# A change to a kernel

A Trainium2 kernel in raw Bass. Each change is traced through the code before it is run; then its result is given, and at the end why.

## The inputs

From the reference program:

~~~python
D_MODEL = 2048
BATCH = 1
SEQ = 256
DEPTH = 1
N_META = 16
BLOCK = 128
PAD = BLOCK - N_META
EPS = 1e-6
NEG = -1e30
FOX_HEADS = 8
FOX_HEAD_DIM = D_MODEL // 16
FOX_WIDTH = FOX_HEADS * FOX_HEAD_DIM
CONV_CH = D_MODEL // 2
CONV_K = 3
GLA_HEADS = 4
GLA_DK = D_MODEL // 16
GLA_DV = D_MODEL // 8
GLA_RANK = 16
GLA_TAU = 16.0
D_FF = D_MODEL * 11 // 4
MLP_CONV_K = 3
SPLIT_SIZES = (FOX_WIDTH, FOX_WIDTH, FOX_WIDTH, FOX_HEADS,
               CONV_CH, CONV_CH, CONV_CH,
               GLA_HEADS * GLA_DK, GLA_HEADS * GLA_DK, GLA_HEADS * GLA_DV, GLA_HEADS * GLA_DV, GLA_RANK,
               D_MODEL, D_MODEL, D_MODEL)
N_IN = sum(SPLIT_SIZES)
SPLIT_POINTS = tuple(sum(SPLIT_SIZES[:i + 1]) for i in range(len(SPLIT_SIZES) - 1))
FOX_F_START = 3 * FOX_WIDTH
kernel_name = 'hybrid_fox_shortconv_gla_block'
_drawn_inputs = setup_inputs
def setup_inputs(seed: int = 0) -> dict:
    key = jax.random.key(seed)
    ks = jax.random.split(key, 20)
    def nrm(k, shape, scale):
        return jax.random.normal(k, shape, jnp.float32) * scale
    w_in = nrm(ks[3], (DEPTH, D_MODEL, N_IN), D_MODEL ** -0.5)
    w_in = w_in.at[:, :, FOX_F_START:FOX_F_START + FOX_HEADS].multiply(0.1)
    return {
        'x': nrm(ks[0], (BATCH, SEQ, D_MODEL), 1.0),
        'meta_tokens': nrm(ks[1], (N_META, D_MODEL), 1.0),
        'norm1_g': 1.0 + nrm(ks[2], (DEPTH, D_MODEL), 0.1),
        'w_in': w_in,
        'fox_b_f': 3.0 + nrm(ks[4], (DEPTH, FOX_HEADS), 0.1),
        'gate_b': nrm(ks[5], (DEPTH, 3 * D_MODEL), 0.01),
        'conv_w': nrm(ks[6], (DEPTH, CONV_K, CONV_CH), CONV_K ** -0.5),
        'gla_w_g2': nrm(ks[7], (DEPTH, GLA_RANK, GLA_HEADS * GLA_DK), GLA_RANK ** -0.5),
        'gla_b_g': nrm(ks[8], (DEPTH, GLA_HEADS * GLA_DK), 0.1),
        'gla_norm_g': 1.0 + nrm(ks[9], (DEPTH, GLA_HEADS * GLA_DV), 0.1),
        'w_a_o': nrm(ks[10], (DEPTH, FOX_WIDTH, D_MODEL), FOX_WIDTH ** -0.5),
        'w_b_o': nrm(ks[11], (DEPTH, CONV_CH, D_MODEL), CONV_CH ** -0.5),
        'w_c_o': nrm(ks[12], (DEPTH, GLA_HEADS * GLA_DV, D_MODEL), (GLA_HEADS * GLA_DV) ** -0.5),
        'w_o': nrm(ks[13], (DEPTH, D_MODEL, D_MODEL), D_MODEL ** -0.5),
        'norm2_g': 1.0 + nrm(ks[14], (DEPTH, D_MODEL), 0.1),
        'w_up': nrm(ks[15], (DEPTH, D_MODEL, 2 * D_FF), D_MODEL ** -0.5),
        'mlp_conv_w': nrm(ks[16], (DEPTH, MLP_CONV_K, 2 * D_FF), MLP_CONV_K ** -0.5),
        'w_down': nrm(ks[17], (DEPTH, D_FF, D_MODEL), D_FF ** -0.5),
        'final_norm_g': 1.0 + nrm(ks[18], (D_MODEL,), 0.1),
    }
def setup_inputs(seed=0):
    import zlib
    import numpy as np
    out = dict(_drawn_inputs(seed))
    spreads = {}
    factors = {'fox_b_f': 50.656, 'gate_b': 24.155, 'gla_b_g': 4.522}
    for name, (base, spread) in spreads.items():
        noise = np.random.default_rng([zlib.crc32(name.encode()), seed]).standard_normal(out[name].shape)
        drawn = base * np.exp(spread * noise) if base else spread * noise
        out[name] = __import__('jax').numpy.asarray(drawn.astype(out[name].dtype))
    for name, factor in factors.items():
        out[name] = (out[name] * factor).astype(out[name].dtype)
    return out
~~~

## The kernel

This version passes the check below. Parts that the changes do not touch are left out, as marked.

~~~python
from contextlib import ExitStack
import concourse.bass as bass
from concourse import mybir
ALU = mybir.AluOpType
ACT = mybir.ActivationFunctionType
F32 = mybir.dt.float32
F32R = mybir.dt.float32r
AX_X = mybir.AxisListType.X
P = 128
EPS = 1e-6
NEG = -1e30
SLOTS = 4
LOOK = 3
KJ = 4
COLS = 256
DCOLS = 512
class Phase:
    def __init__(self, prev, trips, segments, double=()):
# ... lines 19 to 22 left out
        last = min(segments[-1], prev.segments[-1]) if prev else SLOTS
# ... lines 24 to 40 left out
def hybrid_layer(nc, x, meta_tokens, norm1_g, w_in, fox_b_f, gate_b, conv_w, gla_w_g2, gla_b_g,
                 gla_norm_g, w_a_o, w_b_o, w_c_o, w_o, norm2_g, w_up, mlp_conv_w, w_down,
                 final_norm_g, out):
    _, SEQ, D = x.shape
    META = meta_tokens.shape[0]
    T = META + SEQ
    KT = D // P
    FH = fox_b_f.shape[1]
    CONV_K, CH = conv_w.shape[1:]
    FW = w_a_o.shape[1]
    RANK, GK = gla_w_g2.shape[1:]
    GH = GK // P
# ... lines 53 to 56 left out
    Q0 = META - (CONV_K - 1)
    NQ = T - Q0
    QM = META - Q0
    C0 = Q0 - (CONV_K - 1)
    NC = T - C0
# ... lines 62 to 81 left out
    NWC, XC = 32, 256
    BR = Phase(None, GH, [4] * 9, double=(3,))
# ... lines 84 to 86 left out
    DN = Phase(UP, D // DCOLS // 2, [4] * 11)
    DK = KJ * COLS // DCOLS
    DQ = FT // DK
    BR_SET, BR_PER = (0, 0), (4, 4)
    SCQ, MXQ = 12, 24
    FS = T // 2
    NCV = CONV_K * CH // P
    GT_SET = tuple(BR_SET[s] + BR.trips * BR_PER[s] for s in range(2))
# ... lines 95 to 97 left out
    with ExitStack() as ctx:
        def sem(name):
            return ctx.enter_context(nc.semaphore(name))
        keep = ExitStack()
        def sb(name, shape, dt=F32, scope=None):
# ... lines 103 to 108 stand in the diff
        hi = sb("hi", [P, SLOTS, KJ * COLS], F32R)
        lo = sb("lo", [P, SLOTS, KJ * COLS], F32R)
        hT = sb("hT", [P, KT, T])
        par = sb("par", [P, 2 * KT + 3 * KT + 8 + GH])
        cvw = sb("cvw", [P, CONV_K, CH // P])
        mcw = sb("mcw", [P, CONV_K, 2 * FT])
        N2, GB, GN, BG = KT, 2 * KT, 5 * KT, 5 * KT + 8
        NPAR = BG + GH
        ones_r = sb("ones_r", [32 + FH, P], F32R)
        ident = sb("ident", [P, P])
# ... lines 119 to 128 left out
        bf = sb("bf", [FH, 1])
# ... lines 130 to 132 left out
        pro = ExitStack()
        xa = sb("xa", [P, XC], F32, pro)
        xb = sb("xb", [P, 2, D], F32, pro)
        prow = sb("prow", [P, 5, P], F32, pro)
        nw = sb("nw", [P, KT, NWC], F32, pro)
        nws = sb("nws", [P, KT, NWC], F32, pro)
        wg2 = sb("wg2", [P, GK], F32, pro)
        fsel = sb("fsel", [P, FH], F32, pro)
        msel = sb("msel", [P, META], F32, pro)
        diag = sb("diag", [P, T], F32, pro)
        nrw = sb("nrw", [P, T], F32, pro)
        fmin = sb("fmin", [FH, T], F32, pro)
# ... lines 145 to 152 stand in the diff
        bo_h = sb("bo_h", [P, 3, BKT, NQ], F32R, br_out)
        bo_l = sb("bo_l", [P, 3, BKT, NQ], F32R, br_out)
        brt = ExitStack()
        ball = sb("ball", [P, GH, T], F32, brt)
        crow = sb("crow", [FH, T], F32, brt)
        ctok = sb("ctok", [P, 2, FH], F32, brt)
        ctok0 = sb("ctok0", [QM, FH], F32, brt)
# ... lines 160 to 188 left out
        cc, ch = fv[:, :, 0:NC], fk[:, :, 0:NC]
# ... lines 190 to 223 left out
        NG = D // DCOLS
# ... lines 225 to 233 left out
        set_free = [sem("set0_free"), sem("set1_free")]
        vec = sem("vec")
        x_in = [sem(f"x_in{c}") for c in range(4)]
        xa_in, xa_ps, xa_copied, wg2_in = sem("xa_in"), sem("xa_ps"), sem("xa_copied"), sem("wg2_in")
        g1_in, g1_ps, g1_ok = sem("g1_in"), sem("g1_ps"), sem("g1_ok")
# ... lines 239 to 244 left out
        par_t, par_ok = sem("par_t"), sem("par_ok")
        xt_ps, xt_copied, x_squared = sem("xt_ps"), sem("xt_copied"), sem("x_squared")
        msum_ps, stat_inv, stat_root, diag_ready, rs1_ps, rs1_ready = (
            sem(n) for n in ("msum_ps", "stat_inv", "stat_root", "diag_ready", "rs1_ps", "rs1_ready"))
        sel_ready = sem("sel_ready")
        xg_hi, xg_lo = sem("xg_hi"), sem("xg_lo")
        narrow_ps, nrw_ready, f_abs = sem("narrow_ps"), sem("nrw_ready"), sem("f_abs")
        z_ps, z_abs, z_min, z_exp, z_log, f_log = (sem(n) for n in ("z_ps", "z_abs", "z_min", "z_exp", "z_log", "f_log"))
# ... lines 253 to 286 left out
        def subs(row):
            return row.rearrange("p (i t) -> p i t", t=SB)
        def chunks(row):
            return row[:, META:T].rearrange("p (c t) -> p c t", c=2)
        wi = w_in[0]
# ... lines 292 to 302 stand in the diff
                    sp.sem_inc(sp_turn, 1)
                s = ph.slot(q)
                sp.dma_start(panel(raw, s), w[k0 * P:(k0 + KJ) * P, bass.ds(col, COLS)].rearrange("(j p) n -> p j n", p=P)
# ... lines 306 to 311 stand in the diff
                    branch_panels(i, p_, col)
                    if i + p_ == 0:
                        for at, src, rows in ((N2, norm2_g[0], KT),
                                              (GB, gate_b[0], 3 * KT), (GN, gla_norm_g[0], 8), (BG, gla_b_g[0], GH)):
                            sp.dma_start(prow[at:at + rows, 0, :], src.rearrange("(a b) -> a b", b=P)).then_inc(par_in, 16)
                        sp.dma_start(prow[0:CONV_K * CH // P, 1, :],
                                     conv_w[0].rearrange("k (a b) -> (k a) b", b=P)).then_inc(par_in, 16)
                        sp.dma_start(bf[:], fox_b_f[0].rearrange("(a b) -> a b", b=1)).then_inc(small_in, 16)
                        sp.wait_ge(g1_ps, 1)
                        for k in range(CONV_K):
                            sp.dma_start(prow[0:2 * FT, 2 + k, :], mlp_conv_w[0, k].rearrange("(a b) -> a b", b=P)).then_inc(par_in, 16)
                for q in range(4):
                    sp.wait_ge(lo_ready, BR.before(i, 12 + q))
# ... lines 325 to 344 left out
            for i in range(DN.trips):
                for q in range(DN.n):
                    sp.wait_ge(lo_ready, DN.before(i, q))
                    k0, g = (q % DQ) * DK, 2 * i + q // DQ
                    if q % DQ == 0:
                        sp.sem_inc(sp_turn, 1)
# ... lines 351 to 353 left out
                    if i == 0 and q == SLOTS:
                        sp.wait_ge(set_free[1], DN_SET[1])
                        sp.dma_start(gf[:].rearrange("p g n -> p (g n)"), final_norm_g.partition_broadcast(P)).then_inc(gf_in, 16)
            for n, (g, b) in enumerate(((0, 0), (1, 0), (NG - 1, 0), (0, 1), (NG - 1, 1))):
                sp.wait_ge(y_scaled, n + 1)
                store(sp, g, b)
            sp.wait_ge(y_out, 2 * NG * 16)
        @block.gpsimd
        def _(pool):
            nc.gpsimd.memset(ident[:], 0.0).then_inc(const_set, 1)
# ... lines 364 to 368 left out
            nc.gpsimd.memset(wg2[:], 0.0).then_inc(narrow_zero, 1)
# ... lines 370 to 397 left out
            nc.gpsimd.dma_start(nw[:, :, 0:FH], wi[:, FOX_F:FOX_F + FH].rearrange("(k p) n -> p k n", p=P)).then_inc(narrow_in, 16)
            nc.gpsimd.dma_start(nw[:, :, FH:FH + RANK],
                                wi[:, GLA_LR:GLA_LR + RANK].rearrange("(k p) n -> p k n", p=P)).then_inc(narrow_in, 16)
            for j in range(4):
                nc.gpsimd.dma_start(wg2[NWC * j + FH:NWC * j + FH + RANK, :], gla_w_g2[0]).then_inc(wg2_in, 16)
            pool.wait_ge(narrow_in, 32)
            pool.wait_ge(g1_ok, 1)
            nc.gpsimd.tensor_tensor(nws[:], nw[:], g1[:].unsqueeze(2).broadcast_to([P, KT, NWC]), ALU.mult).then_inc(narrow_ok, 1)
# ... lines 406 to 411 left out
        def _(act):
            def round_panel(ph, i, q):
                s = ph.slot(q)
                act.wait_ge(landed[s], ph.landed(i, q))
                act.wait_ge(panel_used, ph.before(i, q))
                nc.scalar.copy(hi[:, s, :], raw[:, s, :]).then_inc(hi_ready, 1)
            def pair_done(ph, i, q):
                act.wait_ge(panel_used, ph.panel(i, q) + 1)
            act.sem_inc(hi_ready, SLOTS)
            act.wait_ge(const_set, 3)
# ... lines 422 to 477 stand in the diff
            def mixers(i, q):
                if q == 0:
                    act.wait_ge(b_ready, i + 1)
                    nc.scalar.activation(bh[:], ball[:, bass.ds(i, 1), :].rearrange("p a t -> p (a t)"),
                                         ACT.Copy, scale=1.0 / 16).then_inc(bh_ready, 1)
# ... lines 483 to 487 left out
                if q == 4:
                    act.wait_ge(off_sub, i + 1)
                    nc.scalar.activation(ql[:, :, META:T], ql[:, :, META:T], ACT.Abs)
                    nc.scalar.activation(ql[:, LV - 1, 0:META], ql[:, LV - 1, 0:META], ACT.Abs).then_inc(off_abs, 1)
# ... lines 492 to 495 left out
                if q == 8:
                    act.wait_ge(kd_ps, i + 1)
                    nc.scalar.copy(kdtok0[:], AUX[0][0:META, 0:P])
                    nc.scalar.copy(kdtok[:], AUX[0][:, P:2 * P]).then_inc(kdtok_ready, 1)
                if q == 11:
                    act.wait_ge(gv_ps, i + 1)
                    nc.scalar.copy(gvt[:].rearrange("p c v -> p (c v)"), AUX[2][:, 0:2 * DV])
                    nc.scalar.copy(gvt0[:], AUX[3][0:META, 0:DV]).then_inc(gvt_ready, 1)
                if q == 13:
                    act.wait_ge(st0_ps, i + 1)
                    nc.scalar.copy(state[:, 0, :], AUX[3][:, 0:DV]).then_inc(st0_ready, 1)
# ... lines 507 to 513 left out
                if q == 17:
                    act.wait_ge(vt_ps, i + 1)
                    nc.scalar.copy(vtok[:].rearrange("p c h d -> p (c h d)"), AUX[2])
                    nc.scalar.copy(vtok0[:].rearrange("p h d -> p (h d)"), AUX[1][0:META, 0:2 * P]).then_inc(vtok_ready, 1)
# ... lines 518 to 520 left out
                if q == 21:
                    act.wait_ge(ctok_ps, i + 1)
                    nc.scalar.copy(ctok[:].rearrange("p b h -> p (b h)"), AUX[2][:, 0:2 * FH])
                    nc.scalar.copy(ctok0[:], AUX[2][0:QM, 2 * FH:3 * FH]).then_inc(ctok_copied, 1)
                if q in (22, 23):
                    h = q - 22
                    act.wait_ge(smax_ready, i * 2 + (h + 1))
                    for rows, a, b, t in ((P, 0, T, 0), (P, T, T + META + P, 1), (QM, T + META + P, 432, 2)):
                        ins = nc.scalar.activation(sc[0:rows, h, a:b], sc[0:rows, h, a:b], ACT.Exp,
                                                   bias=nmax[0:rows, h, t:t + 1], accum_out=psum_row[0:rows, h, t:t + 1])
# ... lines 531 to 534 left out
                if q in (26, 28):
# ... lines 536 to 539 left out
                    nc.scalar.copy(pt[:], AUX[0][:, 0:384])
                    nc.scalar.copy(pt0[:], AUX[2][0:META, 0:2 * P + QM]).then_inc(pt_copied, 1)
                if q == 27:
                    act.wait_ge(oc_full, i + 1)
                    nc.scalar.copy(bo_h[:, 2, bass.ds(i * 2, 2), :], sil[:]).then_inc(oc_hi, 1)
                if q == 30:
                    act.wait_ge(pv_ps, i * 2 + 2)
# ... lines 547 to 553 stand in the diff
                        mixers(i, q - SCQ)
                    elif i > 0:
                        mixers(i - 1, q + MXQ)
                    if q == SCQ - 1:
                        act.wait_ge(ob_full, i + 1)
                        nc.scalar.copy(bo_h[:, 1, bass.ds(i * 2, 2), :], cy).then_inc(ob_hi, 1)
            def gate_trip(i, first):
                for q in range(GT.n):
                    round_panel(GT, i, q + LOOK)
# ... lines 563 to 566 left out
                    if q in (3, 7, 11):
                        g = q // 4
                        act.wait_ge(set_free[g % 2], i * 3 + (GT_SET[g % 2] + (1 + g // 2)))
                        for n in range(2):
                            ins = nc.scalar.activation(gate[:, g, n, :], gate[:, g, n, :], ACT.Sigmoid,
                                                       bias=par[:, bass.ds(i * 2 + (GB + g * KT + n), 1)])
                        ins.then_inc(gate_ready, 1)
                    if q == GT.n - 1:
                        act.wait_ge(mix_full, i + 1)
                        nc.scalar.copy(mix_h[:, bass.ds(i * 2, 2), :], mixf[:]).then_inc(mix_hi, 1)
# ... lines 577 to 579 left out
            with act.Fori(0, WO.trips) as i:
                for q in range(WO.n):
                    round_panel(WO, i, q + LOOK)
                    if q % 4 == 3:
                        pair = q // 4
                        act.wait_ge(set_free[pair], i + (WO_SET[pair] + 1))
                        nc.scalar.activation(osqm[:], hT[:, bass.ds(i * 4 + 2 * pair, 2), Q0:T], ACT.Square).then_inc(h2_squared, 1)
# ... lines 587 to 591 left out
            def up_trip(i, first):
                for q in range(UP.n):
# ... lines 594 to 600 left out
                    if q == UP.n - 1:
                        act.wait_ge(act_full, i + 1)
                        nc.scalar.copy(act_h[:, bass.ds(i * 2, 2), :], yu[:]).then_inc(act_hi, 1)
# ... lines 604 to 606 left out
            def down_trip(i):
                for q in range(DN.n):
# ... lines 609 to 618 left out
                    if q % DQ == DQ - 1 and g < NG - 1:
                        for b in range(2):
                            act.wait_ge(set_free[g % 2], DN_SET[g % 2] + 2 * (g // 2) + b + 1)
                            nc.scalar.activation(sq3[:, b, :], ybuf[:, g, b, :], ACT.Square,
                                                 accum_out=ysq[:, b, g:g + 1]).then_inc(y_squared, 1)
            for i in range(DN.trips):
                down_trip(i)
            def square_last(b):
                act.wait_ge(last_sum, b + 1)
                nc.scalar.activation(sq3[:, b, :], ybuf[:, NG - 1, b, :], ACT.Square,
                                     accum_out=ysq[:, b, NG - 1:NG]).then_inc(last_squared, 1)
# ... lines 630 to 649 left out
        def _(dve):
            chain = [0, 0, 0]
            def link(ins):
                chain[2] += 1
                ins.then_inc(vec, 1)
            def linked(i):
                dve.wait_ge(vec, i * chain[1] + (chain[0] + chain[2]))
# ... lines 657 to 665 left out
            def split_panel(ph, i, q):
                s = ph.slot(q)
                dve.wait_ge(hi_ready, ph.panel(i, q) + 1)
                nc.vector.tensor_tensor(lo[:, s, :], raw[:, s, :], hi[:, s, :].bitcast(F32),
                                        ALU.subtract).then_inc(lo_ready, 1)
            def pair_done(ph, i, q):
                dve.wait_ge(panel_used, ph.panel(i, q) + 1)
# ... lines 673 to 681 left out
            def evacuate(dst, ph, i, q, st, n, a=0):
                pair_done(ph, i, q)
                r = rs1[:, a:a + n].unsqueeze(1).broadcast_to([P, 2, n])
                nc.vector.tensor_tensor(dst, pset(st, n), r, ALU.mult).then_inc(set_free[st], 1)
# ... lines 686 to 689 left out
            nc.vector.tensor_reduce(fsel[:], ident[:].rearrange("p (j r) -> p r j", r=NWC)[:, 0:FH, :], AX_X, ALU.add).then_inc(sel_ready, 1)
            nc.vector.tensor_reduce(msel[:], ident[:].rearrange("p (c m) -> p m c", m=META), AX_X, ALU.add).then_inc(sel_ready, 1)
            nc.vector.memset(sst[:], 1.0)
            nc.vector.memset(psum_row[:], 1.0)
            nc.vector.memset(gqk[:, 0, 0:Q0], 0.0)
            link(nc.vector.memset(every[:], 0.0))
            linked(0)
            link(nc.vector.memset(subs(every[:])[:, :, 0:1], 1.0))
            dve.wait_ge(xa_ps, 1)
            for n in range(2):
# ... lines 700 to 734 stand in the diff
                    link(nc.vector.scalar_tensor_tensor(out=sst[:, 4, :], in0=sst[:, 4, :], scalar=-0.5, in1=sst[:, 0, :],
                                                        op0=ALU.mult, op1=ALU.mult))
                    linked(0)
                    link(nc.vector.scalar_tensor_tensor(out=sst[:, 2, :], in0=sst[:, 4, :], scalar=1.5, in1=sst[:, 2, :],
                                                        op0=ALU.add, op1=ALU.mult))
                    linked(0)
                    nc.vector.tensor_scalar(diag[:, 0:META], ident[:, 0:META], sst[:, 2, 2:3], None, ALU.mult)
# ... lines 742 to 764 stand in the diff
                    dve.wait_ge(z_log, 1)
                    for g in range(GH):
                        for a, b in ((0, META), (META, META + P), (META + P, T)):
                            ins = nc.vector.tensor_tensor_scan(ball[:, g, a:b], zall[:, g, a:b], lall[:, g, a:b], 0.0, ALU.add, ALU.subtract)
                        ins.then_inc(b_ready, 1)
# ... lines 770 to 773 left out
            def mixers(i, q):
# ... lines 775 to 777 left out
                if q == 14:
# ... lines 779 to 787 left out
                    nc.vector.tensor_tensor(cst[32:32 + FH], cneg[:], cst[0:FH].bitcast(F32), ALU.subtract).then_inc(cneg_ready, 1)
# ... lines 789 to 804 left out
                if q == 5:
                    dve.wait_ge(set_free[0], i * BR_PER[0] + (BR_SET[0] + 2))
# ... lines 807 to 889 left out
                if q == 24:
# ... lines 891 to 898 left out
                    dve.wait_ge(set_free[1], i * BR_PER[1] + (BR_SET[1] + 4))
# ... lines 900 to 916 left out
                if q == 3:
                    pair_done(BR, i, q + SCQ)
                    nc.vector.tensor_tensor(gqk[:, 1, :], ps[:, 1, 0:T], rs1[:], ALU.mult)
                    nc.vector.scalar_tensor_tensor(out=gqk[:, 0, Q0:T], in0=ps[:, 0, Q0:T], scalar=float(P) ** -0.5, in1=rs1[:, Q0:T],
                                                   op0=ALU.mult, op1=ALU.mult).then_inc(set_free[0], 1)
                if q == 19:
                    pair_done(BR, i, q + SCQ)
                    nc.vector.scalar_tensor_tensor(out=fq[:, :, Q0:T], in0=pset(0, NQ), scalar=float(P) ** -0.5,
                                                   in1=rs1[:, Q0:T].unsqueeze(1).broadcast_to([P, 2, NQ]),
                                                   op0=ALU.mult, op1=ALU.mult).then_inc(set_free[0], 1)
                if q in (7, 11, 15, 23):
# ... lines 928 to 936 stand in the diff
                    link(nc.vector.tensor_tensor(cc, cc, ch, ALU.mult))
                if q == 9:
                    linked(0)
                    for k in range(CONV_K):
                        for n in range(2):
                            tap = cvw[:, k, bass.ds(i * 2 + n, 1)]
                            if k == 0:
                                ins = nc.vector.tensor_scalar(cy[:, n, :], cc[:, n, 0:NQ], tap, None, ALU.mult)
# ... lines 945 to 949 left out
                if q == 10:
                    link(nc.vector.tensor_tensor(cy, cy, rs1[:, Q0:T].unsqueeze(1).broadcast_to([P, 2, NQ]), ALU.mult))
                    linked(0)
                if q == SCQ - 1:
                    pair_done(BR, i, q)
                    nc.vector.tensor_tensor(cy, cy, pset(2, NQ), ALU.mult).then_inc(ob_full, 1)
                    dve.wait_ge(ob_hi, i + 1)
                    nc.vector.tensor_tensor(bo_l[:, 1, bass.ds(i * 2, 2), :], cy,
# ... lines 958 to 964 stand in the diff
                        mixers(i, q - SCQ)
                    elif i > 0:
                        mixers(i - 1, q + MXQ)
                    if q < SCQ:
                        conv_branch(i, q)
            straight_done()
            def gate_trip(i, first):
                if not first:
                    trip(1)
                for q in range(GT.n):
# ... lines 975 to 980 left out
                    if q == 13:
                        dve.wait_ge(gate_ready, i * 3 + 1)
                        pair_done(GT, i, q)
                        nc.vector.tensor_tensor(mixf[:], pset(1, NQ), gate[:, 0], ALU.mult).then_inc(set_free[1], 1)
                    if q == 15:
                        dve.wait_ge(gate_ready, i * 3 + 2)
                        dve.wait_ge(set_free[1], i * 3 + (GT_SET[1] + 2))
                        pair_done(GT, i, q)
                        nc.vector.tensor_tensor(mixt[:], pset(0, NQ), gate[:, 1], ALU.mult).then_inc(set_free[0], 1)
                        dve.wait_ge(gate_ready, i * 3 + 3)
                        dve.wait_ge(set_free[0], i * 3 + (GT_SET[0] + 3))
                        link(nc.vector.tensor_tensor(mixf[:], mixf[:], mixt[:], ALU.add))
                        linked(0 if first else i)
                    if q == 17:
                        pair_done(GT, i, q)
                        nc.vector.tensor_tensor(mixt[:], pset(1, NQ), gate[:, 2], ALU.mult).then_inc(set_free[1], 1)
                        dve.wait_ge(set_free[1], i * 3 + (GT_SET[1] + 3))
                        nc.vector.tensor_tensor(mixf[:], mixf[:], mixt[:], ALU.add).then_inc(mix_full, 1)
# ... lines 999 to 1009 left out
            with dve.Fori(0, WO.trips) as i:
                for q in range(WO.n):
                    split_panel(WO, i, q + LOOK)
                    if q % 4 == 3:
                        pair = q // 4
                        at = bass.ds(i * 4 + 2 * pair, 2)
                        pair_done(WO, i, q)
                        nc.vector.tensor_tensor(hT[:, at, Q0:T], hT[:, at, Q0:T], pset(pair, NQ), ALU.add).then_inc(set_free[pair], 1)
                        dve.wait_ge(h2_squared, i * 2 + (pair + 1))
                        for n in range(2):
                            nc.vector.tensor_tensor(sqsum[:, 0:NQ], sqsum[:, 0:NQ], osqm[:, n, :], ALU.add).then_inc(h2sq_sum, 1)
# ... lines 1021 to 1077 left out
            def down_trip(i):
                for q in range(DN.n):
                    if not (i == DN.trips - 1 and q + LOOK >= DN.n):
                        split_panel(DN, i, q + LOOK)
                    if q % DQ == DQ - 1:
# ... lines 1083 to 1087 left out
                        for b in range(2):
                            nc.vector.tensor_tensor(ybuf[:, g, b, :], ybuf[:, g, b, :], ps[:, 2 * (g % 2) + b, :],
                                                    ALU.add).then_inc(set_free[g % 2], 1)
            for i in range(DN.trips):
                down_trip(i)
            def add_last(b):
                dve.wait_ge(last_ps, b + 1)
                part = ybuf[:, NG - 1, b, :]
                nc.vector.tensor_tensor(part, part, ps[:, 2 * ((NG - 1) % 2) + b, :], ALU.add).then_inc(last_sum, 1)
# ... lines 1097 to 1102 left out
            def refine_last(b):
# ... lines 1104 to 1109 left out
                nc.vector.scalar_tensor_tensor(out=tokst[:, 2, b:b + 1], in0=tokst[:, 3, b:b + 1], scalar=1.5,
                                               in1=tokst[:, 2, b:b + 1], op0=ALU.add, op1=ALU.mult).then_inc(fst_ready, 1)
# ... lines 1112 to 1130 left out
            scale_rows(NG - 1, 0)
            add_last(1)
            invert_last(1)
            refine_last(1)
            scale_rows(0, 1)
# ... lines 1136 to 1145 stand in the diff
                        mh, ml = (t[:, a:] for t in moving(j))
                        w_hi, w_lo = tiles(hi, s, j, m), tiles(lo, s, j, m)
                        nc.tensor.matmul(acc, w_hi, mh, start=first and j == 0, stop=False)
                        nc.tensor.matmul(acc, w_hi, ml, start=False, stop=False)
                        ins = nc.tensor.matmul(acc, w_lo, mh, start=False, stop=last and j == KJ - 1)
                ins.then_inc(panel_used, 1)
            def x_window(kt0, a, n):
                return lambda j: (xh[:, kt0 + j, a:a + n], xl[:, kt0 + j, a:a + n])
            pe.sem_inc(panel_used, SLOTS)
            pe.wait_ge(const_set, 3)
            def keep_warm(n, bank):
# ... lines 1157 to 1187 stand in the diff
                    nc.tensor.transpose(AUX[0][:, NPAR:NPAR + NCV], prow[0:NCV, 1, :], ident[0:NCV, 0:NCV])
                    for k in range(CONV_K):
# ... lines 1190 to 1214 stand in the diff
                    nc.tensor.transpose(AUX[0][0:META, 0:P], kd[:, 0:META], ident[:])
                    nc.tensor.transpose(AUX[0][:, P:2 * P], kd[:, META:META + P], ident[:]).then_inc(kd_ps, 1)
                if q == 8:
                    pe.wait_ge(off_ready, i + 1)
                    for n, bank, at, skip in ((1, 1, 0, 0), (0, 1, 2 * P, 64), (2, 2, 0, 0), (3, 2, 2 * P, 0)):
                        for c in range(2):
                            tok = META + c * P
                            w = P - skip
# ... lines 1223 to 1226 left out
                if q == 10:
                    pe.wait_ge(off_masked, i + 1)
                    pe.wait_ge(set_free[1], i * BR_PER[1] + (BR_SET[1] + 2))
# ... lines 1230 to 1245 left out
            def gla_output(i):
# ... lines 1247 to 1249 left out
                for e in range(2):
                    o = AUX[1 + 2 * e]
                    cols = slice(e * P, (e + 1) * P)
# ... lines 1253 to 1258 left out
            def fox_scores(i):
                pe.wait_ge(set_free[0], i * BR_PER[0] + (BR_SET[0] + 4))
                pe.wait_ge(set_free[1], i * BR_PER[1] + (BR_SET[1] + 3))
                pe.wait_ge(cneg_ready, i + 1)
                pe.wait_ge(vtok_ready, i + 1)
                for h in range(2):
# ... lines 1265 to 1268 left out
                    at = T + META + P
# ... lines 1270 to 1276 left out
            def fox_transposes(i, h):
# ... lines 1278 to 1288 left out
                nc.tensor.transpose(AUX[2][0:META, 2 * P:2 * P + QM], sc[0:QM, h, t1 + META + P:t1 + 2 * META + P],
                                    ident[0:QM, 0:QM]).then_inc(pt_ps, 1)
            def fox_output(i, h):
# ... lines 1292 to 1298 left out
                nc.tensor.matmul(o[:, Q0:META], vtok0[:, h, :], pt0[:, 2 * P:2 * P + QM], start=True, stop=True).then_inc(pv_ps, 1)
            def mixers(i, q):
# ... lines 1301 to 1306 left out
                if q == 16:
                    pe.wait_ge(go_copied, i + 1)
                    pe.wait_ge(set_free[0], i * BR_PER[0] + (BR_SET[0] + 3))
# ... lines 1310 to 1324 left out
            window = [(C0, NC), (C0, NC), (Q0, NQ)] + [(0, T)] * 4 + [(Q0, NQ)] * 2
            for i in range(BR.trips):
                for q in range(BR.n):
                    pair = q // 4
                    st = (0, 1, 2, 0, 1, 0, 1, 0, 1)[pair]
                    before = (0, 0, 0, 1, 1, 2, 2, 3, 3)[pair]
                    if q % 4 == 0 and pair != 2 and i + before > 0:
                        pe.wait_ge(set_free[st], i * BR_PER[st] + (BR_SET[st] + before))
# ... lines 1333 to 1344 stand in the diff
                        mixers(i, q - SCQ)
                    elif i > 0:
                        mixers(i - 1, q + MXQ)
            def gate_trip(i, first):
                for q in range(GT.n):
                    if q < 12:
                        g, kq = q // 4, q % 4
                        st, before = g % 2, g // 2
                        mv = x_window(kq * KJ, Q0, NQ)
                        last = 3
                    else:
                        g, kq = (q - 12) // 2, q % 2
                        st, before = (g + 1) % 2, 1 + (g + 1) // 2
                        mv = (lambda g, k0: lambda j: (bo_h[:, g, k0 + j, :], bo_l[:, g, k0 + j, :]))(g, kq * KJ)
                        last = 1
                    if kq == 0:
                        pe.wait_ge(set_free[st], i * 3 + (GT_SET[st] + before))
                    if first and q == 12:
                        pe.wait_ge(oa_lo, BR.trips)
# ... lines 1364 to 1369 left out
            with pe.Fori(0, WO.trips) as i:
                for q in range(WO.n):
                    st, kq = q // 4, q % 4
                    if kq == 0:
                        pe.wait_ge(set_free[st], i + WO_SET[st])
# ... lines 1375 to 1377 left out
            def up_trip(i, first):
                for q in range(UP.n):
                    st, kq = q // 4, q % 4
                    if kq == 0:
                        pe.wait_ge(set_free[st], i + UP_SET[st])
# ... lines 1383 to 1385 left out
                    if first and q == 1:
                        pe.wait_ge(h2sq_sum, KT)
# ... lines 1388 to 1391 left out
            def down_rows(i, q, b):
                s, st = DN.slot(q), (i * 2 + q // DQ) % 2
                for j in range(DK):
                    kt = (q % DQ) * DK + j
# ... lines 1396 to 1401 left out
            def down_trip(i):
                for q in range(DN.n - SLOTS if i == DN.trips - 1 else DN.n):
                    g, kq = 2 * i + q // DQ, q % DQ
                    st = g % 2
# ... lines 1406 to 1446 left out
~~~

## The check

Each version is built for the chip and then run in the instruction-level simulator with its race detector on. The run must end, and the outputs must be finite and agree with the reference within bounds. A version can fail by a data race, a semaphore race, a deadlock, NaN or inf, wrong values, a read of memory that it has not written, or a refusal by the build. The simulator fills memory that was never written with NaN and refuses most reads of bytes that still belong to an earlier tile.

## Change 1, to the kernel above

~~~diff
--- before.py
+++ after.py
@@ -103,6 +103,7 @@
             return (scope or keep).enter_context(nc.sbuf_tensor(name, shape, dt))
         ps = ctx.enter_context(nc.psum_tensor("ps", [P, 8, 512], F32))
         AUX = [ps[:, 4 + b, :] for b in range(4)]
+        ZB = [ps[:, 0, :], AUX[1], ps[:, 1, :], AUX[3]]
         def pset(s, n):
             return ps[:, 4:7:2, 0:n] if s == 2 else ps[:, 2 * s:2 * s + 2, 0:n]
         raw = sb("raw", [P, SLOTS, KJ * COLS])
@@ -145,8 +146,8 @@
         flog = sb("flog", [FH, T], F32, pro)
         zall = sb("zall", [P, GH, T], F32, pro)
         lall = sb("lall", [P, GH, T], F32, pro)
-        xsq = sb("xsq", [P, 2, 512], F32, pro)
-        ssq = sb("ssq", [P, 9], F32, pro)
+        xsq = sb("xsq", [P, D], F32, pro)
+        ssq = sb("ssq", [P, 3], F32, pro)
         sst = sb("sst", [P, 5, 3], F32, pro)
         pro.close()
         br_out = ExitStack()
@@ -292,11 +293,12 @@
         block = ctx.enter_context(nc.Block())
         @block.sync
         def _(sp):
+            def load_input(c):
+                cols = slice(c * KJ * P, (c + 1) * KJ * P)
+                sp.dma_start(xb[:, :, cols], x[0, :, cols].rearrange("(b p) n -> p b n", p=P)).then_inc(x_in[c], 16)
+            load_input(0)
             sp.dma_start(prow[0:KT, 4, :], norm1_g[0].rearrange("(a b) -> a b", b=P)).then_inc(g1_in, 16)
             sp.dma_start(xa[:], meta_tokens.rearrange("m (c n) -> c m n", n=XC)).then_inc(xa_in, 16)
-            for c in range(4):
-                cols = slice(c * KJ * P, (c + 1) * KJ * P)
-                sp.dma_start(xb[:, :, cols], x[0, :, cols].rearrange("(b p) n -> p b n", p=P)).then_inc(x_in[c], 16)
             def load(ph, i, q, w, k0, col):
                 sp.wait_ge(lo_ready, ph.before(i, q))
                 if k0 == 0:
@@ -306,6 +308,8 @@
                              ).then_inc(landed[s], 16)
             def branch_panels(i, p_, col):
                 for q in range(4):
+                    if i + p_ == 0 and q:
+                        load_input(q)
                     load(BR, i, 4 * p_ + q, wi, q * KJ, i * COLS + col)
             for i in range(BR.trips):
                 for p_, col in enumerate((SC_C, SC_H, SC_B)):
@@ -422,56 +426,58 @@
             nc.scalar.activation(warm[:], ones[:, 0:1], ACT.Sqrt)
             act.wait_ge(g1_ps, 1)
             nc.scalar.copy(g1[:], ps[:, 2, 0:KT]).then_inc(g1_ok, 1)
-            act.wait_ge(g1_ok, 1)
-            def square_input(c):
-                act.wait_ge(x_in[c], 16)
-                for b in range(2):
-                    if c:
-                        act.wait_ge(x_squared, 2 * c + b - 1)
-                    nc.scalar.activation(xsq[:, b, :], xb[:, b, c * 512:(c + 1) * 512], ACT.Square,
-                                         accum_out=ssq[:, 4 * b + c:4 * b + c + 1]).then_inc(x_squared, 1)
+            act.wait_ge(xa_in, 16)
+            nc.scalar.activation(xsq[:, 0:XC], xa[:], ACT.Square, accum_out=ssq[:, 2:3]).then_inc(x_squared, 1)
+            def square_input(b):
+                act.wait_ge(x_squared, b + 1)
+                nc.scalar.activation(xsq[:], xb[:, b, :], ACT.Square, accum_out=ssq[:, b:b + 1]).then_inc(x_squared, 1)
+            def copy_input(pair):
+                act.wait_ge(xt_ps, pair + 1)
+                nc.scalar.copy(hT[:, 2 * pair:2 * pair + 2, META:T], AUX[pair % 4].rearrange("p (k t) -> p k t", k=2)
+                               ).then_inc(xt_copied, 1)
             def round_input(pair):
                 act.wait_ge(xt_copied, pair + 1)
                 for kt in (2 * pair, 2 * pair + 1):
                     ins = nc.scalar.activation(xh[:, kt, :], hT[:, kt, :], ACT.Copy, scale=g1[:, kt:kt + 1])
                 ins.then_inc(xg_hi, 1)
+            act.wait_ge(g1_ok, 1)
+            act.wait_ge(xa_copied, 1)
             for c in range(4):
-                square_input(c)
-                if c == 0:
-                    act.wait_ge(xa_copied, 1)
+                copy_input(2 * c)
+                copy_input(2 * c + 1)
                 round_input(2 * c)
                 round_input(2 * c + 1)
-                if c:
-                    round_panel(BR, 0, c - 1)
-            act.wait_ge(xa_in, 16)
-            act.wait_ge(x_squared, 7)
-            nc.scalar.activation(xsq[:, 0, 0:XC], xa[:], ACT.Square, accum_out=ssq[:, 8:9]).then_inc(x_squared, 1)
+                round_panel(BR, 0, c)
+            for c in range(4):
+                act.wait_ge(x_in[c], 16)
             def first_branch(q):
-                if q == 0:
+                if q in (1, 2):
+                    square_input(q - 1)
+                if q == 3:
                     act.wait_ge(stat_inv, 1)
                     nc.scalar.activation(sst[:, 2, :], sst[:, 1, :], ACT.Sqrt).then_inc(stat_root, 1)
-                if q == 2:
+                if q == 5:
                     act.wait_ge(par_t, 1)
                     nc.scalar.copy(par[:, N2:], AUX[0][:, N2:NPAR])
                     nc.scalar.copy(cvw[:].rearrange("p k a -> p (k a)"), AUX[0][:, NPAR:NPAR + NCV])
                     nc.scalar.copy(mcw[:].rearrange("p k a -> p (k a)"), AUX[0][:, NPAR + NCV:NPAR + NCV + CONV_K * 2 * FT]
                                    ).then_inc(par_ok, 1)
                     act.wait_ge(par_ok, 1)
-                if q == 5:
+                if q == 7:
                     act.wait_ge(small_in, 16)
                     act.wait_ge(z_min, 1)
                     for n in range(2):
-                        ins = nc.scalar.activation(flog[:, n * FS:(n + 1) * FS], AUX[n][0:FH, T:T + FS], ACT.Abs, bias=bf[:, 0:1])
+                        ins = nc.scalar.activation(flog[:, n * FS:(n + 1) * FS], ZB[2 * n][0:FH, T:T + FS], ACT.Abs, bias=bf[:, 0:1])
                     ins.then_inc(f_abs, 1)
                     for g in range(GH):
-                        ins = nc.scalar.activation(lall[:, g, :], AUX[g][:, 0:T], ACT.Abs, bias=par[:, BG + g:BG + g + 1])
+                        ins = nc.scalar.activation(lall[:, g, :], ZB[g][:, 0:T], ACT.Abs, bias=par[:, BG + g:BG + g + 1])
                     ins.then_inc(z_abs, 1)
-                if q == 6:
+                if q == 8:
                     act.wait_ge(f_abs, 1)
                     nc.scalar.activation(flog[:], flog[:], ACT.Exp, scale=-1.0)
                     act.wait_ge(z_abs, 1)
                     nc.scalar.activation(lall[:], lall[:], ACT.Exp, scale=-1.0).then_inc(z_exp, 1)
-                if q == 7:
+                if q == 9:
                     act.wait_ge(z_exp, 1)
                     nc.scalar.activation(flog[:], flog[:], ACT.Ln, bias=ones[0:FH, 0:1]).then_inc(f_log, 1)
                     nc.scalar.activation(lall[:], lall[:], ACT.Ln, bias=ones[:, 0:1]).then_inc(z_log, 1)
@@ -547,7 +553,8 @@
                     nc.scalar.copy(bo_h[:, 0, bass.ds(i * 2, 2), :], ps[:, 5:8:2, Q0:T]).then_inc(oa_hi, 1)
             for i in range(BR.trips):
                 for q in range(BR.n):
-                    round_panel(BR, i, q + LOOK)
+                    if i + q > 0:
+                        round_panel(BR, i, q + LOOK)
                     if i == 0 and q < SCQ:
                         first_branch(q)
                     if q >= SCQ:
@@ -700,35 +707,28 @@
                 ins = nc.vector.tensor_copy(hT[:, n:KT:2, 0:META],
                                             ps[:, 1, n * P:(n + 1) * P].rearrange("p (c m) -> p c m", m=META))
             ins.then_inc(xa_copied, 1)
-            def copy_input(pair):
-                dve.wait_ge(xt_ps, pair + 1)
-                at = 4 + 2 * (pair % 2)
-                nc.vector.tensor_copy(hT[:, 2 * pair:2 * pair + 2, META:T], ps[:, at:at + 2, 0:SEQ]).then_inc(xt_copied, 1)
             def split_input(pair):
                 dve.wait_ge(xg_hi, pair + 1)
                 for kt in (2 * pair, 2 * pair + 1):
                     ins = nc.vector.scalar_tensor_tensor(out=xl[:, kt, :], in0=hT[:, kt, :], scalar=g1[:, kt:kt + 1],
                                                          in1=xh[:, kt, :].bitcast(F32), op0=ALU.mult, op1=ALU.subtract)
                 ins.then_inc(xg_lo, 1)
-            copy_input(0)
-            for pair in range(1, KT // 2):
-                copy_input(pair)
-                split_input(pair - 1)
-                if pair in (5, 7):
-                    split_panel(BR, 0, (pair - 5) // 2)
-            split_input(KT // 2 - 1)
-            split_panel(BR, 0, 2)
-            def first_branch(q):
-                if q == 0:
-                    dve.wait_ge(x_squared, 9)
-                    link(nc.vector.tensor_reduce(sst[:, 3, 0:2], ssq[:, 0:8].rearrange("p (b c) -> p b c", b=2), AX_X, ALU.add))
+            for c in range(4):
+                split_input(2 * c)
+                split_input(2 * c + 1)
+                split_panel(BR, 0, c)
+                if c == 0:
                     dve.wait_ge(msum_ps, 1)
                     link(nc.vector.tensor_copy(sst[0:META, 3, 2:3], ps[0:META, 3, 0:1]))
-                    linked(0)
-                    link(nc.vector.tensor_scalar(sst[:, 0, :], sst[:, 3, :], 1.0 / D, EPS, ALU.mult, ALU.add))
+            def first_branch(q):
+                if q == 2:
+                    linked(0)
+                    dve.wait_ge(x_squared, 3)
+                    link(nc.vector.tensor_scalar(sst[:, 0, 0:2], ssq[:, 0:2], 1.0 / D, EPS, ALU.mult, ALU.add))
+                    link(nc.vector.tensor_scalar(sst[:, 0, 2:3], sst[:, 3, 2:3], 1.0 / D, EPS, ALU.mult, ALU.add))
                     linked(0)
                     nc.vector.reciprocal(sst[:, 1, :], sst[:, 0, :]).then_inc(stat_inv, 1)
-                if q == 1:
+                if q == 3:
                     dve.wait_ge(stat_root, 1)
                     link(nc.vector.tensor_tensor(sst[:, 4, :], sst[:, 2, :], sst[:, 2, :], ALU.mult))
                     linked(0)
@@ -742,23 +742,23 @@
                     for b in range(2):
                         ins = nc.vector.tensor_scalar(diag[:, META + b * P:META + (b + 1) * P], ident[:], sst[:, 2, b:b + 1], None, ALU.mult)
                     ins.then_inc(diag_ready, 1)
-                if q == 2:
+                if q == 4:
                     dve.wait_ge(rs1_ps, 1)
                     nc.vector.tensor_copy(rs1[:], AUX[3][:, 0:T]).then_inc(rs1_ready, 1)
                     dve.wait_ge(rs1_ready, 1)
-                if q == 4:
+                if q == 5:
                     dve.wait_ge(narrow_ps, 1)
                     nc.vector.tensor_tensor(nrw[:], AUX[1][:, 0:T], rs1[:], ALU.mult).then_inc(nrw_ready, 1)
-                if q == 5:
+                if q == 6:
                     dve.wait_ge(z_ps, 2)
                     dve.wait_ge(small_in, 16)
                     for n in range(2):
-                        nc.vector.tensor_scalar(fmin[:, n * FS:(n + 1) * FS], AUX[n][0:FH, T:T + FS], bf[:, 0:1], 0.0, ALU.add, ALU.min)
+                        nc.vector.tensor_scalar(fmin[:, n * FS:(n + 1) * FS], ZB[2 * n][0:FH, T:T + FS], bf[:, 0:1], 0.0, ALU.add, ALU.min)
                     for g in range(GH):
                         dve.wait_ge(z_ps, g + 1)
-                        ins = nc.vector.tensor_scalar(zall[:, g, :], AUX[g][:, 0:T], par[:, BG + g:BG + g + 1], 0.0, ALU.add, ALU.min)
+                        ins = nc.vector.tensor_scalar(zall[:, g, :], ZB[g][:, 0:T], par[:, BG + g:BG + g + 1], 0.0, ALU.add, ALU.min)
                     ins.then_inc(z_min, 1)
-                if q == 8:
+                if q == 10:
                     dve.wait_ge(z_min, 1)
                     dve.wait_ge(f_log, 1)
                     nc.vector.tensor_tensor_scan(crow[:], fmin[:], flog[:], 0.0, ALU.add, ALU.subtract).then_inc(c_ready, 1)
@@ -928,9 +928,10 @@
                     dst, a, n = {7: (gv[:], 0, T), 11: (fv[:], 0, T), 15: (fk[:], 0, T), 23: (gr, Q0, NQ)}[q]
                     evacuate(dst, BR, i, q + SCQ, (q // 4) % 2, n, a)
             def conv_branch(i, q):
-                if q in (3, 7):
-                    dst = cc if q == 3 else ch
-                    evacuate(dst, BR, i, q, q // 4, NC, C0)
+                if q == (3 if i else 4):
+                    evacuate(cc, BR, i, 3, 0, NC, C0)
+                if q == 7:
+                    evacuate(ch, BR, i, 7, 1, NC, C0)
                 if q == 8:
                     dve.wait_ge(set_free[1], i * BR_PER[1] + (BR_SET[1] + 1))
                     dve.wait_ge(set_free[0], i * BR_PER[0] + (BR_SET[0] + 1))
@@ -958,7 +959,8 @@
                                             bo_h[:, 1, bass.ds(i * 2, 2), :].bitcast(F32), ALU.subtract).then_inc(bo_lo, 1)
             for i in range(BR.trips):
                 for q in range(BR.n):
-                    split_panel(BR, i, q + LOOK)
+                    if i + q > 0:
+                        split_panel(BR, i, q + LOOK)
                     if i == 0 and q < SCQ:
                         first_branch(q)
                     if q >= SCQ:
@@ -1136,10 +1138,12 @@
             scale_rows(NG - 1, 1)
         @block.tensor
         def _(pe):
-            def use_panel(ph, i, q, st, moving, n, first, last, skip=0):
+            def use_panel(ph, i, q, st, moving, n, first, last, skip=0, between=None):
                 pe.wait_ge(lo_ready, ph.panel(i, q) + 1)
                 s = ph.slot(q)
                 for m in range(2):
+                    if m and between:
+                        between()
                     a = 0 if m else skip
                     acc = pset(st, n)[:, m, a:]
                     for j in range(KJ):
@@ -1157,31 +1161,31 @@
                 for _ in range(n):
                     nc.tensor.matmul(ps[:, bank, 0:P], ident[:], ident[:], start=True, stop=True)
             keep_warm(8, 3)
+            def input_chunk(c):
+                pe.wait_ge(x_in[c], 16)
+                for pair in (2 * c, 2 * c + 1):
+                    if pair >= 4:
+                        pe.wait_ge(xt_copied, pair - 3)
+                    for n in range(2):
+                        cols = slice((2 * pair + n) * P, (2 * pair + n + 1) * P)
+                        for b in range(2):
+                            ins = nc.tensor.transpose(AUX[pair % 4][:, n * SEQ + b * P:n * SEQ + (b + 1) * P], xb[:, b, cols], ident[:])
+                    ins.then_inc(xt_ps, 1)
+            input_chunk(0)
             pe.wait_ge(g1_in, 16)
             nc.tensor.transpose(ps[:, 2, 0:KT], prow[0:KT, 4, :], ident[0:KT, 0:KT]).then_inc(g1_ps, 1)
             pe.wait_ge(xa_in, 16)
             for n in range(2):
                 ins = nc.tensor.transpose(ps[:, 1, n * P:(n + 1) * P], xa[:, n * P:(n + 1) * P], ident[:])
             ins.then_inc(xa_ps, 1)
-            keep_warm(4, 3)
-            for pair in range(KT // 2):
-                if pair % 2 == 0:
-                    pe.wait_ge(x_in[pair // 2], 16)
-                if pair >= 2:
-                    pe.wait_ge(xt_copied, pair - 1)
-                for kt in (2 * pair, 2 * pair + 1):
-                    cols = slice(kt * P, (kt + 1) * P)
-                    for b in range(2):
-                        ins = nc.tensor.transpose(AUX[kt % 4][:, b * P:(b + 1) * P], xb[:, b, cols], ident[:])
-                ins.then_inc(xt_ps, 1)
-                keep_warm(3, 3)
-            keep_warm(4, 3)
+            keep_warm(8, 3)
+            pe.wait_ge(x_squared, 1)
+            pe.wait_ge(sel_ready, 2)
+            nc.tensor.matmul(ps[0:META, 3, 0:1], msel[:], ssq[:, 2:3], start=True, stop=True).then_inc(msum_ps, 1)
+            input_chunk(1)
+            keep_warm(3, 2)
             def first_branch(q):
-                if q == 0:
-                    pe.wait_ge(x_squared, 9)
-                    pe.wait_ge(sel_ready, 2)
-                    nc.tensor.matmul(ps[0:META, 3, 0:1], msel[:], ssq[:, 8:9], start=True, stop=True).then_inc(msum_ps, 1)
-                if q == 1:
+                if q == 4:
                     pe.wait_ge(par_in, 128)
                     pe.wait_ge(xt_copied, KT // 2)
                     nc.tensor.transpose(AUX[0][:, 0:NPAR], prow[0:NPAR, 0, :], ident[0:NPAR, 0:NPAR])
@@ -1190,25 +1194,25 @@
                         at = NPAR + NCV + k * 2 * FT
                         ins = nc.tensor.transpose(AUX[0][:, at:at + 2 * FT], prow[0:2 * FT, 2 + k, :], ident[0:2 * FT, 0:2 * FT])
                     ins.then_inc(par_t, 1)
-                if q == 2:
+                if q == 5:
                     pe.wait_ge(diag_ready, 1)
                     nc.tensor.matmul(AUX[3][:, 0:T], ones[:], diag[:], start=True, stop=True).then_inc(rs1_ps, 1)
-                if q == 3:
+                if q == 5:
                     pe.wait_ge(narrow_ok, 1)
                     for k in range(KT // 4):
                         for j in range(4):
                             ins = nc.tensor.matmul(AUX[1][NWC * j:NWC * (j + 1), 0:T], nws[:, 4 * j + k, :], hT[:, 4 * j + k, :],
                                                    start=k == 0, stop=k == KT // 4 - 1, tile_position=(0, NWC * j))
                     ins.then_inc(narrow_ps, 1)
-                if q == 4:
+                if q == 6:
                     pe.wait_ge(nrw_ready, 1)
                     pe.wait_ge(wg2_in, 64)
                     pe.wait_ge(rs1_ready, 1)
-                    pe.wait_ge(par_ok, 1)
+                    pe.wait_ge(set_free[0], 1)
                     for n in range(2):
-                        nc.tensor.matmul(AUX[n][0:FH, T:T + FS], fsel[:], nrw[:, n * FS:(n + 1) * FS], start=True, stop=True)
+                        nc.tensor.matmul(ZB[2 * n][0:FH, T:T + FS], fsel[:], nrw[:, n * FS:(n + 1) * FS], start=True, stop=True)
                     for g in range(GH):
-                        nc.tensor.matmul(AUX[g][:, 0:T], wg2[:, g * P:(g + 1) * P], nrw[:], start=True, stop=True).then_inc(z_ps, 1)
+                        nc.tensor.matmul(ZB[g][:, 0:T], wg2[:, g * P:(g + 1) * P], nrw[:], start=True, stop=True).then_inc(z_ps, 1)
             def gla_state_parts(i, q):
                 if q == 7:
                     pe.wait_ge(kd_ready, i + 1)
@@ -1333,12 +1337,15 @@
                     if i == 0 and pair == 0:
                         pe.wait_ge(xg_lo, 2 * (q + 1))
                     if i == 0 and q == 8:
+                        pe.wait_ge(par_ok, 1)
+                    if i == 0 and q == 12:
                         pe.wait_ge(z_abs, 1)
                         pe.wait_ge(z_min, 1)
                     if i > 0 and q == 8:
                         pe.wait_ge(oa_lo, i)
                     a, n = window[pair]
-                    use_panel(BR, i, q, st, x_window((q % 4) * KJ, a, n), n, q % 4 == 0, q % 4 == 3, Q0 if pair == 3 else 0)
+                    between = (lambda c: lambda: input_chunk(c))(q + 2) if i == 0 and q < 2 else None
+                    use_panel(BR, i, q, st, x_window((q % 4) * KJ, a, n), n, q % 4 == 0, q % 4 == 3, Q0 if pair == 3 else 0, between)
                     if i == 0 and q < SCQ:
                         first_branch(q)
                     if q >= SCQ:
~~~

### Trace

1. The hunks in order.
   - `ZB` names banks 0, 5, 1, 7.
   - `xsq` grows from 4096 to 8192 bytes and `ssq` shrinks to 3 columns, both in the `pro` scope.
   - SP interleaves `load_input(c)` with the first four panels.
   - ACT takes over `copy_input` (AUX to `hT`), squares whole rows, rounds panels 0..3 before the loop, and shifts the `first_branch` trips.
   - DVE loses `copy_input`, splits panels 0..3 early, reads `ZB`, and evacuates `cc` at q=4 in trip 0.
   - PE gets `between` and `input_chunk`, uses `keep_warm(3, 2)`, and writes the z products to `ZB`. It waits `set_free[0]` >= 1 in place of `par_ok`. The `par_ok` wait goes to q=8 and the `z_abs`/`z_min` waits to q=12.

2. Space. The listed `pro` buffers sum to xa 1024, xb 16384, prow 2560, nw 2048, nws 2048, wg2 2048, fsel 32, msel 64, diag, nrw, fmin and flog 4352, zall and lall 8704, xsq 8192, ssq 12, sst 60. That is 47532 bytes. `bo_h` and `bo_l` take 2*3*8*258*4 = 49536 over the same bytes, so `pro` still ends below the `brt` buffers, given stack order. The first overlay writes come at q=11. `bo_h[:,1]` covers part of xb, last read by PE in chunk 3 and by ACT in `square_input(1)` at q=2. `bo_l[:,1]` covers zall/lall, whose scans DVE issues at q=10. No new overlap appears.

3. Can the input pipeline hang? PE runs chunk 0 (pairs 0, 1), then g1, xa, msum after `x_squared` >= 1, then chunk 1. ACT produces that increment right after the g1 copy. ACT then copies pairs 0, 1 and rounds them, and DVE splits them, which gives `xg_lo` = 2. Panel 0 proceeds on that, and chunk 2 goes in between its two halves. Pair 4 waits `xt_copied` >= 1 and reuses AUX[0]; pair 7 waits >= 4 and reuses AUX[3]. Panel 1 needs `xg_lo` = 4, which chunk 1 supplies, and holds chunk 3. Panels 2 and 3 need 6 and 8. SP needs only the initial credits for panels 0..3. The chain advances.

4. Are banks 1, 2 and 3 free when rewritten? The xa transposes in bank 1 are read before `xa_copied`; ACT waits on it before the rounds that lead to `xg_lo`. The g1 read of bank 2 precedes ACT's `x_squared` increment, which PE waits on before `keep_warm(3, 2)`. DVE reads the msum in bank 3 before splitting later panels, and panel 4 waits on `lo_ready`. All three hold.

5. Statistics. `ssq[:, 2:3]` holds the xa sums and columns 0 and 1 the two row blocks. `x_squared` reaches 1 + 2 = 3, and DVE waits for 3 at q=2. `linked(0)` separates the `sst` writes from the reciprocal. ACT's square root at q=3 waits `stat_inv`, and `diag_ready` comes at DVE q=3 before PE q=5. This gives correct values.

6. With `par_ok` gone from PE q=6, what orders DVE's read of `par[:, BG+g]` at q=6? DVE issues `split_panel(BR, 0, 9)` first, which waits on `hi_ready` from ACT's round of panel 9. ACT issues that round at q=6, after it passed `act.wait_ge(par_ok, 1)` at q=5. The read is covered.

7. Later cycles. PE q=6 needs `set_free[0]` >= 1 from DVE q=4, which needs `rs1_ps` from PE q=5 and panel 3. ACT q=5 needs `par_t` from PE q=4; `par_in` is 8 DMAs, 128. ACT q=7 needs `z_min` from DVE q=6, whose inputs come from PE q=6. PE q=8 needs `par_ok` and q=12 needs `z_abs`. No cycle. Bank 6 is free by `xt_copied` >= 8 at q=4.

8. Banks of the z products. PE issues, in order: f half 0 to `ZB[0]` (bank 0), f half 1 to `ZB[2]` (bank 1), then g=0 to bank 0, g=1 to bank 5, g=2 to bank 1, g=3 to bank 7, each g incrementing `z_ps`. Before the change f sat in AUX[0] and AUX[1], the banks of g=0 and g=1.

9. Does DVE's wait still cover both f banks? DVE runs `dve.wait_ge(z_ps, 2)` and then reads `ZB[2 * n][0:FH, T:T + FS]` for n = 0 and 1. At `z_ps` = 2 only g=0 and g=1 have finished. Bank 0 has no further write in this group. Bank 1 still has the g=2 matmul to come, on all 128 partitions, columns 0:272, while DVE reads bank 1, partitions 0..7, columns 272:408. The wait for `z_ps` >= 3 stands only in the later `for g in range(GH)` loop, after both fmin instructions.

10. Could another wait order that pair? `small_in` is a DMA count. The split of panel 9 waits on ACT's round, which needs panel 5 used, before the z matmuls. PE issues g=2 without waiting for any DVE read of f. So the pair is unordered in both directions. The bytes are disjoint, yet the Trainium skill's PSUM page says a TensorE write and a VectorE read on one bank and quadrant at the same time collide, whatever the address, and asks for guarding by bank. Quadrant 0 of bank 1 is shared here.

11. ACT's reads of `ZB` wait `z_min` >= 1, which follows all four `z_ps` waits, so they are safe. Panel 12's reuse of banks 0 and 1 waits for `z_abs` and `z_min`.

12. Weighing. The pipeline, space and statistics close. What remains is one unordered PE write and DVE read in bank 1, quadrant 0, caused by moving the second f half from the bank of g=1 to the bank of g=2 while the threshold stays 2. The numbers would be right without the collision, so the expected first failure is the race detector's report of a PSUM bank conflict.

Verdict before the run: it fails with a data race (chance of passing: 8 in 100).

### Result

The version failed with a data race.

~~~text
PsumBankConflict: PSUM bank conflict (core 0): DVE READ(ps) and the earlier PE WRITE(ps) both use PSUM bank 1, partitions 0-31, and nothing orders them: the earlier instruction is PE instruction #250 and engine DVE is only synchronized with PE instructions through #249.
Prior Instruction I-4642 :  PE Matmult out=[dt.float32@ps_set+512:[[4096, 128], [1, 272]]] in=[dt.float32@nrw_set:[[272, 128], [1, 272]], dt.float32@wg2_set+256:[[512, 128], [1, 128]]] start_tensor_calc=True stop_tensor_calc=True tile_size=(128, 128) tile_position=(0, 0)  update:S[z_ps]++1
Current Instruction I-2607 : DVE TensorScalarPtr out=[dt.float32@fmin_set+136:[[272, 8], [1, 136]]] in=[dt.float32@ps_set+784:[[4096, 8], [1, 136]], dt.float32@bf_set:[[1, 8], [1, 1]], 0] op0=AluOpType.add reverse0=False op1=AluOpType.min reverse1=False apply_transpose=False is_tensor_scalar_addr=False is_scalar_tensor_tensor=False is_tensor_tensor_scan=False negate_second_output=False 
~~~

## Trying a fix

Step 9 already found this fault. Prior I-4642 is the g=2 product into `ZB[2]`, bank 1, PE instruction #250; current I-2607 is the `fmin` read of the second f half there. DVE is synchronized only through #249, g=1, so `z_ps` must reach 3 first.

~~~diff
--- before.py
+++ after.py
@@ -751,5 +751,5 @@
                     nc.vector.tensor_tensor(nrw[:], AUX[1][:, 0:T], rs1[:], ALU.mult).then_inc(nrw_ready, 1)
                 if q == 6:
-                    dve.wait_ge(z_ps, 2)
+                    dve.wait_ge(z_ps, 3)
                     dve.wait_ge(small_in, 16)
                     for n in range(2):
~~~

At `z_ps` >= 3 both f products and the g=0 and g=2 products in banks 0 and 1 are complete; only g=3 may remain, in bank 7, which the f reads leave alone. PE needs nothing from DVE between g=1 and g=2, so the higher count cannot deadlock. ACT still waits for `z_min`. The remaining risk is a later fault that the early stop hid, perhaps around unprinted lines; bank reuse at panels 8 and 12 recounts clean. Chance of passing: 88 in 100.

The patched version passed the check.

The run confirms that a threshold of 3 orders the pair and that no later fault shows in the simulator; the patched version was not run on a chip. It cures the fault and keeps all of the change. It gives up a little overlap: the first `fmin` read and the `zall` reads of g=0 and g=1 use banks 0 and 5, and now also wait for g=2. The printed code shows no other such place.

## Why change 1 failed

The deciding rule, in the message and on the PSUM page of the Trainium skill, is that order is needed per bank and quadrant, not per address. The original threshold of 2 was enough because f shared its banks with g=0 and g=1, the last writers there. The page says overlapping accesses raise `PSUM_COLLISION` and colliding readers mostly get wrong data, so a run on a chip could end with that error or hold wrong values whenever the two overlap (not run).

The trace in hindsight. The forecast before the first run was right. Steps 8 and 9 decided it, and step 10 rightly found no other wait between the two accesses.

Step 2 is false in its total, "That is 47532 bytes": its own terms add up to 47528. The conclusion does not change. Its `bo_h` size also uses a factor of 8 for `BKT`, whose definition is left out. Its stack order is an assumption about how the allocator places the buffers; the allocation lines of `pro`, `bo_h`, `bo_l` and the first `brt` buffers are printed.

The patched version keeps the new input pipeline, the `par_ok` move and the statistics. Its pass supports the conclusions of steps 3 to 7 in the simulator only, and tests none of those hunks alone.

To carry over. When a change moves PSUM results to other banks while a counted wait keeps its threshold, list which producer writes each bank and quadrant last. Check that the threshold covers that producer, or that the producer itself waits for the read, even where the columns are disjoint.
